# A change to a kernel

A Trainium2 kernel in Tile for eight cores. Each change is traced through the code before it is run; then its result is given, and at the end why.

## The inputs

From the reference program:

~~~python
D_MODEL = 1024
BATCH = 1
SEQ = 512
DEPTH = 1
SB_HEADS = 8
SB_HEAD_DIM = 64
SB_WIDTH = SB_HEADS * SB_HEAD_DIM
SB_BLOCK = 128
POOL_WINDOWS = (2, 4, 8, 16)
POOL_GROUPS = 4
POOL_GROUP_DIM = 64
POOL_WIDTH = POOL_GROUPS * POOL_GROUP_DIM
GM_GROUPS = 4
GM_GROUP_DIM = 64
GM_WIDTH = GM_GROUPS * GM_GROUP_DIM
GM_CHUNK = 128
N_BRANCH = 3
D_FF = 4 * D_MODEL
RMS_EPS = 1e-6
IN_SIZES = (SB_WIDTH, SB_WIDTH, SB_WIDTH, POOL_WIDTH, GM_WIDTH, GM_WIDTH, N_BRANCH * D_MODEL)
D_IN = sum(IN_SIZES)
IN_SPLITS = tuple(int(s) for s in np.cumsum(IN_SIZES)[:-1])
kernel_name = "hybrid_stickbreak_pool_gmlp_block"
_drawn_inputs = setup_float32
def setup_float32(seed: int = 0) -> dict:
    key = jax.random.key(0)
    ks = jax.random.split(key, 18)
    def nrm(k, shape, scale):
        return jax.random.normal(k, shape, jnp.float32) * scale
    def gain(k, shape):
        return 1.0 + 0.05 * jax.random.normal(k, shape, jnp.float32)
    return {
        "x": nrm(ks[0], (BATCH, SEQ, D_MODEL), 1.0),
        "w_in": nrm(ks[1], (DEPTH, D_MODEL, D_IN), D_MODEL ** -0.5),
        "w_pool": nrm(ks[2], (DEPTH, POOL_GROUPS, POOL_GROUP_DIM, POOL_GROUP_DIM), POOL_GROUP_DIM ** -0.5),
        "pool_scale": gain(ks[3], (DEPTH, POOL_WIDTH)),
        "gm_gain": gain(ks[4], (DEPTH, GM_WIDTH)),
        "w_spatial": nrm(ks[5], (DEPTH, GM_GROUPS, GM_CHUNK, GM_CHUNK), GM_CHUNK ** -0.5),
        "b_spatial": gain(ks[6], (DEPTH, GM_GROUPS, GM_CHUNK)),
        "w_br_sb": nrm(ks[7], (DEPTH, SB_WIDTH, D_MODEL), SB_WIDTH ** -0.5),
        "w_br_pool": nrm(ks[8], (DEPTH, POOL_WIDTH, D_MODEL), POOL_WIDTH ** -0.5),
        "w_br_gm": nrm(ks[9], (DEPTH, GM_WIDTH, D_MODEL), GM_WIDTH ** -0.5),
        "w_out": nrm(ks[10], (DEPTH, D_MODEL, D_MODEL), D_MODEL ** -0.5),
        "g_mix_pre": gain(ks[11], (DEPTH, D_MODEL)),
        "g_mix_post": gain(ks[12], (DEPTH, D_MODEL)),
        "g_ff_pre": gain(ks[13], (DEPTH, D_MODEL)),
        "g_ff_post": gain(ks[14], (DEPTH, D_MODEL)),
        "w_ff_in": nrm(ks[15], (DEPTH, D_MODEL, D_FF), D_MODEL ** -0.5),
        "w_ff_out": nrm(ks[16], (DEPTH, D_FF, D_MODEL), D_FF ** -0.5),
    }
def setup_float32(seed=0):
    import zlib
    import numpy as np
    out = dict(_drawn_inputs(seed))
    spreads = {}
    factors = {'gm_gain': 4.758, 'b_spatial': 3.078}
    for name, (base, spread) in spreads.items():
        noise = np.random.default_rng([zlib.crc32(name.encode()), seed]).standard_normal(out[name].shape)
        drawn = base * np.exp(spread * noise) if base else spread * noise
        out[name] = __import__('jax').numpy.asarray(drawn.astype(out[name].dtype))
    for name, factor in factors.items():
        out[name] = (out[name] * factor).astype(out[name].dtype)
    return out
def setup_inputs():
    return {k: jnp.asarray(v).astype(jnp.bfloat16) for k, v in setup_float32(0).items()}
~~~

## The kernel

This version passes the check below.

~~~python
import numpy as np
import ml_dtypes
from concourse import mybir, bass
from concourse import replica_groups as rg
BF = mybir.dt.bfloat16
F32 = mybir.dt.float32
AF = mybir.ActivationFunctionType
OP = mybir.AluOpType
ET = mybir.EngineType
GROUPS = [list(range(8))]
EPS = 1e-6
S8 = ("core_a", "core_b", "hbm")
LNSET = "natural_log_exp_and_others"
GESET = "gelu_apprx_tanh_and_others"
RSSET = "abs_reciprocal_sqrt_and_small"
def input_shard_spec():
    return {
        "x": (None, S8, None),
        "w_spatial": (None, None, "hbm", None),
        "b_spatial": (None, None, "hbm"),
        "w_br_sb": (None, None, S8),
        "w_br_pool": (None, None, S8),
        "w_br_gm": (None, None, S8),
        "w_out": (None, S8, None),
        "w_ff_in": (None, None, S8),
        "w_ff_out": (None, S8, None),
    }
def pool_bands():
    b = np.zeros((2, 80, 4, 64), np.float32)
    for v in range(2):
        for g in range(4):
            w = 2 ** (g + 1)
            for t in range(64):
                n = min(t + 1, w) if v == 0 else w
                b[v, t + 17 - w:t + 17, g, t] = 1.0 / n
                b[v, t + 16, g, t] -= 1.0
    return b.astype(ml_dtypes.bfloat16)
def kernel(tc, ins, outs):
    nc = tc.nc
    with tc.sbuf_pool(name="sb", bufs=1) as sb, tc.psum_pool(name="ps", bufs=1) as pp:
        with tc.manual_schedule(engines={ET.PE, ET.Activation, ET.DVE, ET.SP}):
            body(tc, nc, ins, outs[0], sb, pp)
def body(tc, nc, ins, out, sb, pp):
    V, A, G, T, SP = nc.vector, nc.scalar, nc.gpsimd, nc.tensor, nc.sync
    def bank(i, shape, dt=F32):
        return pp.tile(shape, dt, tag=f"b{i}", name=f"b{i}")
    def st(shape, dt, name):
        return sb.tile(shape, dt, name=name)
    def mm(out, lhsT, rhs, start, stop):
        return T.matmul(out, lhsT, rhs, start=start, stop=stop, skip_group_check=True)
    def after(load, dep):
        tc.add_manual_dep(load.ins, dep.ins.name, mybir.DependencyInfo(mybir.DependencyClass.Sync, mybir.DependencyReason.DATA), reason="order")
    def gather(dst, src, pat, stream, **kw):
        with tc.collective(replica_groups=GROUPS, shared_outs=[dst], sems=1, stream=stream) as cc:
            inc = cc.remote_dma_broadcast_einops(dst, src, remote_sem=cc.sems[0], **pat, **kw)
            cc.wait_inc(cc.sems[0], inc, acquire=[dst])
        return cc.last_trigger
    gr1 = st([8, 128], BF, "gr1")
    A.dma_start(out=gr1[:], in_=ins["g_mix_pre"][0].rearrange("(k p) -> k p", p=128))
    A.preload_act_table_set(RSSET)
    xs = st([64, 1024], BF, "xs")
    SP.dma_start(out=xs[:], in_=ins["x"][0])
    wr = ins["w_in"][0].rearrange("(k p) n -> p k n", p=128)
    wqk = st([128, 8, 128], BF, "wqk")
    wv = st([128, 8, 64], BF, "wv")
    wuv = st([128, 8, 512], BF, "wuv")
    SP.dma_start(out=wuv[:, 0:4], in_=wr[:, 0:4, 1792:2304])
    SP.dma_start(out=wuv[:, 4:8], in_=wr[:, 4:8, 1792:2304])
    pid = nc.partition_id()
    SP.dma_start(out=wqk[:, :, 0:64], in_=wr[:, :, bass.ds(pid * 64, 64)])
    SP.dma_start(out=wqk[:, :, 64:128], in_=wr[:, :, bass.ds(pid * 64 + 512, 64)])
    gr = st([20, 128], BF, "gr")
    for i, nm in enumerate(("g_mix_post", "g_ff_pre")):
        SP.dma_start(out=gr[8 * i:8 * i + 8], in_=ins[nm][0].rearrange("(k p) -> k p", p=128))
    for i, nm in enumerate(("pool_scale", "gm_gain")):
        SP.dma_start(out=gr[16 + 2 * i:18 + 2 * i], in_=ins[nm][0].rearrange("(k p) -> k p", p=128))
    wsp = st([64, 4, 128], BF, "wsp")
    bd = st([128, 2, 128], BF, "bd")
    bb = st([128, 2, 64], BF, "bb")
    ident = st([128, 128], BF, "ident")
    dum = st([128, 512], BF, "dum")
    V.memset(dum[:], 0.0)
    pdum = bank(4, [128, 512])
    def dummies(n, b=None):
        p = pdum if b is None else bank(b, [128, 512])
        for i in range(n):
            mm(p[:], dum[:, 0:128], dum[:], True, True)
    G.memset(ident[:], 0.0)
    G.affine_select(out=ident[:], in_=ident[:], compare_op=OP.not_equal, fill=1.0, base=0, pattern=[[-1, 128]], channel_multiplier=1)
    epst = st([128, 1], F32, "epst")
    V.memset(epst[:], 4 * EPS)
    negm = st([128, 128], BF, "negm")
    G.memset(negm[:], 0.0)
    G.affine_select(out=negm[:], in_=negm[:], compare_op=OP.is_gt, fill=-1e30, base=0, pattern=[[1, 128]], channel_multiplier=-1)
    negu = st([128, 128], BF, "negu")
    G.memset(negu[:], -1.0)
    G.affine_select(out=negu[:], in_=negu[:], compare_op=OP.is_ge, fill=0.0, base=0, pattern=[[-1, 128]], channel_multiplier=1)
    causal = st([64, 192], BF, "causal")
    G.memset(causal[:], 1.0)
    G.affine_select(out=causal[:], in_=causal[:], compare_op=OP.is_ge, fill=0.0, base=-64, pattern=[[1, 192]], channel_multiplier=-1)
    nones = st([128, 128], BF, "nones")
    V.memset(nones[:], -1.0)
    ones = st([128, 128], BF, "ones")
    V.memset(ones[:], 1.0)
    hT = st([128, 8, 528], BF, "hT")
    V.memset(hT[:, :, 0:16], 0.0)
    qT = st([128, 512], BF, "qT")
    kT = st([128, 512], BF, "kT")
    vz = st([128, 4, 128], BF, "vz")
    ss2 = st([64, 2], F32, "ss2")
    scr = st([64, 1024], BF, "scr")
    A.activation(scr[:, 0:512], xs[:, 0:512], AF.Square, accum_out=ss2[:, 0:1])
    V.scalar_tensor_tensor(out=scr[:, 512:1024], in0=xs[:, 512:1024], scalar=1.0 / 1024, in1=xs[:, 512:1024], op0=OP.mult, op1=OP.mult, accum_out=ss2[:, 1:2])
    pg1 = bank(1, [128, 8], BF)
    dummies(3)
    T.transpose(pg1[:], gr1[:], ident[0:8, 0:8])
    g1 = st([128, 8], F32, "g1")
    V.tensor_scalar(out=ss2[:, 1:2], in0=ss2[:, 1:2], scalar1=EPS, scalar2=None, op0=OP.add)
    eps1 = st([64, 1], F32, "eps1")
    V.memset(eps1[:], EPS)
    rsx = st([64, 1], F32, "rsx")
    A.activation(rsx[:], ss2[:, 0:1], AF.Abs_reciprocal_sqrt, bias=ss2[:, 1:2], scale=1.0 / 1024)
    A.preload_act_table_set(GESET)
    pw = bank(6, [64, 2, 4, 64], BF)
    V.tensor_copy(g1[:], pg1[:])
    dg = st([64, 64], BF, "dg")
    V.tensor_scalar(out=dg[:], in0=ident[0:64, 0:64], scalar1=rsx[:], scalar2=None, op0=OP.mult)
    px = [bank(b, [128, 4, 64]) for b in (0, 7)]
    for k in range(8):
        mm(px[k // 4][:, k % 4], xs[:, 128 * k:128 * k + 128], dg[:], True, True)
    dummies(1)
    hsr = st([128, 8, 64], BF, "hsr")
    for c in range(4):
        s = slice(2 * c, 2 * c + 2)
        ev1 = V.tensor_tensor(hsr[:, s], px[c // 2][:, 2 * (c % 2):2 * (c % 2) + 2], g1[:, s].unsqueeze(2).to_broadcast([128, 2, 64]), OP.mult)
        trig = gather(hT[:, s, 16:528], hsr[:, s], dict(repeat="R p k f -> S p k (R f)"), f"h{c}")
    ev = st([128, 8, 256], BF, "ev")
    V.memset(qT[64:128], 0.0)
    V.memset(kT[64:128], 0.0)
    V.memset(bd[:], 0.0)
    V.memset(vz[:], 0.0)
    wp = st([128, 8, 256], BF, "wp")
    after(SP.dma_start(out=wv[:], in_=wr[:, :, bass.ds(pid * 64 + 1024, 64)]), ev1)
    SP.dma_start(out=wsp[:], in_=ins["w_spatial"][0].rearrange("g t p -> t g p"))
    SP.dma_start(out=wp[:], in_=wr[:, :, 1536:1792])
    for h in range(2):
        SP.dma_start(out=bb[64 * h:64 * h + 64],
                     in_=ins["b_spatial"][0].rearrange("(t h) s -> h t s", h=2)[h].partition_broadcast(64))
        SP.dma_start(out=bd[64 * h:64 * h + 64, :, 64 * h:64 * h + 64],
                     in_=ins["w_pool"][0].rearrange("(t h) c d -> h c t d", h=2)[h])
    pband = st([80, 4, 64], BF, "pband")
    bands = nc.inline_tensor(pool_bands())
    SP.dma_start(out=pband[:], in_=bands[bass.ds((pid + 7) // 8, 1)].rearrange("v s g t -> s (v g) t"))
    wg = st([128, 3, 8, 128], BF, "wg")
    hp = st([128, 8, 80], BF, "hp")
    with tc.issue_after(trig.ins):
        G.tensor_copy(hp[:, :, 16:80], hsr[:])
    puv = bank(2, [128, 128 + 256])
    pu, pvv = puv[:, 0:128], puv[0:64, 128:384]
    mm(pu[:, 0:64], wuv[:, 0, 0:128], hsr[:, 0], True, False)
    for k in range(8):
        mm(pvv, hsr[:, k], wuv[:, k, 256:512], False, k == 7)
    for k in range(8):
        for t in range(2):
            if k or t:
                mm(pu[:, 64 * t:64 * t + 64], wuv[:, k, 128 * t:128 * t + 128], hsr[:, k], False, k == 7)
    pgv = bank(5, [128, 20], BF)
    T.transpose(pgv[:], gr[:], ident[0:20, 0:20])
    pxo = bank(1, [128, 8, 64], BF)
    for k in range(8):
        T.transpose(pxo[:, k], xs[:, 128 * k:128 * k + 128], ident[0:64, 0:64])
    gu = st([128, 128], F32, "gu")
    gvv = st([64, 256], F32, "gvv")
    A.activation(gvv[:], pvv, AF.Gelu_apprx_tanh)
    A.activation(gu[:], pu, AF.Gelu_apprx_tanh)
    A.preload_act_table_set(LNSET)
    sv = st([64, 1], F32, "sv")
    scv = st([64, 256], F32, "scv")
    V.scalar_tensor_tensor(out=scv[:], in0=gvv[:], scalar=1.0, in1=gvv[:], op0=OP.mult, op1=OP.mult, accum_out=sv[:])
    rsv = st([64, 1], F32, "rsv")
    A.activation(rsv[:], sv[:], AF.Ln, bias=eps1[:], scale=1.0 / 256)
    A.activation(rsv[:], rsv[:], AF.Exp, scale=-0.5)
    pq = [bank(7, [128, 256]), bank(0, [128, 256])]
    order = [(k, i) for k in range(6) for i in (1, 0)] + [(6, 1), (7, 1), (6, 0), (7, 0)]
    for k, i in order:
        mm(pq[i][:], wqk[:, k], hT[:, k, 16 + 256 * i:272 + 256 * i], k == 0, k == 7)
    A.activation(qT[0:64, 256:512], pq[1][0:64], AF.Copy, scale=0.125)
    A.activation(kT[0:64, 256:512], pq[1][64:128], AF.Copy)
    V.tensor_copy(kT[0:64, 0:256], pq[0][64:128])
    kev = V.tensor_scalar(out=qT[0:64, 0:256], in0=pq[0][0:64], scalar1=0.125, scalar2=None, op0=OP.mult)
    vn = st([64, 256], BF, "vn")
    vop = V.tensor_scalar(out=vn[:], in0=gvv[:], scalar1=rsv[:], scalar2=None, op0=OP.mult)
    vpn = st([64, 256], BF, "vpn")
    with tc.collective(replica_groups=GROUPS, shared_outs=[vpn[:]], sems=1, stream="vn") as cc:
        for arm in tc.SwitchCoreId([ET.Pool]):
            rank = arm.logical % 8
            other = rg.logical_to_physical_core_id(arm.logical - rank + (rank ^ 1), arm.node_id_4)
            peer = rg.CoreAddress.from_physical(other)
            cc.remote_dma(vpn[:], vn[:], remote_sem=cc.sems[0], pid=peer.pnc, routing_id=peer.rid,
                          dma_engine_mask=rg.get_dma_mask_from_physical(arm.pa.phys, other))
            cc.wait_inc(cc.sems[0], rg.get_dma_mask_from_physical(other, arm.pa.phys).bit_count(), acquire=[vpn[:]])
    V.tensor_copy(hp[:, :, 0:16], hT[:, :, bass.ds(pid * 64, 16)])
    after(SP.dma_start(out=wg[:, 2], in_=wr[:, :, bass.ds(pid * 128 + 2304 + 2048, 128)]), vop)
    gvec = st([128, 20], F32, "gvec")
    V.tensor_copy(gvec[:], pgv[:])
    gpost, g2, psc, gmgain = gvec[:, 0:8], gvec[:, 8:16], gvec[:, 16:18], gvec[:, 18:20]
    xo = st([128, 8, 64], BF, "xo")
    V.tensor_copy(xo[:], pxo[:])
    gpg2 = st([128, 8], F32, "gpg2")
    V.tensor_tensor(gpg2[:], gpost, g2, OP.mult)
    xg2 = st([128, 8, 64], F32, "xg2")
    G.tensor_tensor(xg2[:], xo[:], g2.unsqueeze(2).to_broadcast([128, 8, 64]), OP.mult)
    units = {0: [(2, 256, 512, 0), (3, 384, 512, 256)],
             1: [(1, 256, 512, 0), (0, 256, 512, 256)],
             2: [(0, 0, 256, 0), (1, 128, 256, 256)]}
    width = {0: 384, 1: 512, 2: 384}
    z = {}
    E = st([128, 3, 512], F32, "E")
    L = st([128, 3, 512], BF, "L")
    at = st([128, 3, 512], BF, "at")
    for b in range(3):
        z[b] = bank(3 + b, [128, width[b]])
        first = True
        for (j, t0, t1, o) in units[b]:
            mm(z[b][:, o:o + t1 - t0], kT[:, 128 * j:128 * j + 128], qT[:, t0:t1], first, False)
            first = False
            if t0 <= 128 * j < t1:
                oo = o + 128 * j - t0
                mm(z[b][:, oo:oo + 128], ident[:], negm[:], False, False)
    def softplus(b):
        w = width[b]
        A.activation(E[:, b, 0:w], z[b][:], AF.Exp)
        A.activation(E[:, b, 0:w], E[:, b, 0:w], AF.Ln, bias=1.0)
        return V.scalar_tensor_tensor(out=L[:, b, 0:w], in0=E[:, b, 0:w], scalar=44.0, in1=z[b][:], op0=OP.min, op1=OP.max)
    def prob(b):
        A.activation(at[:, b, 0:width[b]], z[b][:], AF.Exp)
    wvp = bank(1, [128, 4, 64])
    for n in range(4):
        for k in range(8):
            mm(wvp[:, n], hT[:, k, 16 + 128 * n:144 + 128 * n], wv[:, k], n == 0 and k == 0, k == 7)
    wst = st([64, 2, 4, 64], BF, "wst")
    softplus(0)
    V.tensor_copy(vz[:, :, 0:64], wvp[:])
    after(SP.dma_start(out=wg[:, 0], in_=wr[:, :, bass.ds(pid * 128 + 2304, 128)]), kev)
    SP.dma_start(out=wg[:, 1], in_=wr[:, :, bass.ds(pid * 128 + 2304 + 1024, 128)])
    mm(z[0][:, 256:384], negu[:], L[:, 0, 256:384], False, True)
    mm(z[0][:, 128:256], nones[:], L[:, 0, 256:384], False, False)
    mm(z[0][:, 0:256], negu[:], L[:, 0, 0:256], False, True)
    for m in range(2):
        for g in range(4):
            T.transpose(pw[:, m, g], wsp[:, g, 64 * m:64 * m + 64], ident[0:64, 0:64])
    softplus(1)
    for m, own, c in ((0, pid % 2, 64), (1, (pid + 1) % 2, (pid % 2) * 128)):
        V.tensor_tensor(wst[:, m], pw[:, bass.ds(own, 1)].rearrange("p o g t -> p (o g) t"), causal[:, bass.ds(c, 64)].unsqueeze(1).to_broadcast([64, 4, 64]), OP.mult)
    softplus(2)
    prob(0)
    ppl = bank(0, [80, 256])
    def pproj(k0, k1):
        for k in range(k0, k1):
            mm(ppl[:], hp[:, k], wp[:, k], k == 0, k == 7)
    pproj(0, 4)
    for (o, own) in ((0, False), (256, True)):
        mm(z[1][:, o + 128:o + 256], nones[:], L[:, 0, 256:384], False, False)
        mm(z[1][:, o:o + 256], nones[:], L[:, 0, 0:256], False, False)
        if own:
            mm(z[1][:, o:o + 256], nones[:], L[:, 1, 0:256], False, False)
        mm(z[1][:, o:o + 256], negu[:], L[:, 1, o:o + 256], False, True)
    prob(1)
    pproj(4, 8)
    pmx = bank(2, [128, 2, 64])
    for g in range(4):
        q = slice(64 * (g % 2), 64 * (g % 2) + 64)
        for m in range(2):
            mm(pmx[q, g // 2], (vn, vpn)[m][:, 64 * g:64 * g + 64], wst[:, m, g], g < 2 and m == 0, m == 1)
    gm_ = st([128, 2, 64], F32, "gm_")
    gmt = st([128, 2, 64], BF, "gmt")
    V.tensor_tensor(gm_[:], pmx[:], gmgain.unsqueeze(2).to_broadcast([128, 2, 64]), OP.mult)
    V.tensor_tensor(gm_[:], gm_[:], bb[:], OP.add)
    V.tensor_tensor(gmt[:].rearrange("p t f -> p (t f)"), gm_[:].rearrange("p t f -> p (t f)"), gu[:], OP.mult)
    opg = st([128, 4, 512], BF, "opg")
    gather(opg[:, 2:4], gmt[:], dict(repeat="R p t f -> S p t (R f)"), "gm")
    P = st([80, 256], BF, "P")
    pmb = st([128, 2, 64], BF, "pmb")
    mm(z[2][:, 256:384], negu[:], L[:, 2, 256:384], False, True)
    mm(z[2][:, 128:256], nones[:], L[:, 2, 256:384], False, False)
    mm(z[2][:, 0:256], negu[:], L[:, 2, 0:256], False, True)
    prob(2)
    A.preload_act_table_set(GESET)
    def halves(ap):
        return ap.rearrange("p k (r h f) -> p k h r f", h=2, f=32)
    hTv = halves(hT[:, :, 16:528])
    th = st([128, 2, 3, 256], BF, "th")
    sg = st([128, 3, 256], F32, "sg")
    mg = st([128, 2, 3, 256], BF, "mg")
    mT = st([128, 2, 256], BF, "mT")
    pg, br = {}, {}
    def gate(hf, b, bk, ks=(0, 8)):
        if ks[0] == 0:
            pg[hf, b] = bank(bk, [128, 8, 32])
        for k in range(*ks):
            mm(pg[hf, b][:], wg[:, b, k], hTv[:, k, hf], k == 0, k == 7)
        if ks[1] == 8:
            p = pg[hf, b][:].rearrange("p r f -> p (r f)")
            if hf == 0:
                A.activation(th[:, hf, b], p, AF.Tanh, scale=0.5)
            else:
                A.activation(sg[:, b], p, AF.Exp, scale=-1.0)
    def sigmoid(b, part=None):
        if part != 1:
            A.activation(sg[:, b], sg[:, b], AF.Ln, bias=1.0)
        if part != 0:
            A.activation(th[:, 1, b], sg[:, b], AF.Exp, scale=-1.0)
    po = bank(1, [128, 512])
    oT = st([64, 512], BF, "oT")
    osb = st([128, 4, 512], BF, "osb")
    pat_o = dict(repeat="R (p c) f -> S (R p) c f", sizes={"c": 4})
    mm(po[:, 256:512], vz[:, 2], at[:, 0, 0:256], True, False)
    mm(po[:, 384:512], vz[:, 3], at[:, 0, 256:384], False, False)
    mm(po[:, 256:512], vz[:, 1], at[:, 1, 0:256], False, False)
    mm(po[:, 256:512], vz[:, 0], at[:, 1, 256:512], False, True)
    oev0 = V.tensor_copy(oT[:, 256:512], po[0:64, 256:512])
    V.tensor_copy(P[:], ppl[:])
    gather(osb[:, :, 256:512], oT[:, 256:512], pat_o, "oa")
    gate(0, 2, 6, (0, 4))
    mm(po[:, 0:256], vz[:, 0], at[:, 2, 0:256], False, False)
    mm(po[:, 128:256], vz[:, 1], at[:, 2, 256:384], False, True)
    oev = V.tensor_copy(oT[:, 0:256], po[0:64, 0:256])
    gather(osb[:, :, 0:256], oT[:, 0:256], pat_o, "ob")
    pwin = bank(2, [128, 2, 64])
    for g in range(4):
        mm(pwin[64 * (g % 2):64 * (g % 2) + 64, g // 2], P[:, 64 * g:64 * g + 64], pband[:, g], g < 2, True)
    V.tensor_copy(pmb[:], pwin[:])
    gate(0, 2, 6, (4, 8))
    pl = bank(2, [128, 2, 64])
    for t in range(2):
        mm(pl[:, t], bd[:, t], pmb[:, t], t == 0, True)
    plm = st([128, 2, 64], BF, "plm")
    ple = V.tensor_tensor(plm[:], pl[:], psc.unsqueeze(2).to_broadcast([128, 2, 64]), OP.mult)
    gather(opg[:, 0:2], plm[:], dict(repeat="R p t f -> S p t (R f)"), "pl")
    wbs = st([128, 4, 128], BF, "wbs")
    wbp = st([128, 4, 128], BF, "wbp")
    wo = st([128, 1024], BF, "wo")
    gfb = st([128, 256], BF, "gfb")
    SP.dma_start(out=wbp[:, 2:4], in_=ins["w_br_gm"][0].rearrange("(t p) n -> p t n", p=128))
    SP.dma_start(out=wbs[:], in_=ins["w_br_sb"][0].rearrange("(P c) n -> P c n", c=4))
    after(SP.dma_start(out=wbp[:, 0:2], in_=ins["w_br_pool"][0].rearrange("(t p) n -> p t n", p=128)), oev)
    after(SP.dma_start(out=wo[:], in_=ins["w_out"][0]), ple)
    gfsrc = ins["g_ff_post"][0].rearrange("(q c) -> q c", q=4)
    SP.dma_start(out=gfb[:], in_=gfsrc.partition_broadcast(32))
    w1 = st([128, 8, 512], BF, "w1")
    w2 = st([128, 4, 1024], BF, "w2")
    w1r = ins["w_ff_in"][0].rearrange("(k p) n -> p k n", p=128)
    w2r = ins["w_ff_out"][0].rearrange("(m p) n -> p m n", p=128)
    def load_w1(ks, dep):
        for k in ks:
            ld = SP.dma_start(out=w1[:, 2 * k:2 * k + 2], in_=w1r[:, 2 * k:2 * k + 2])
            if k == ks[0]:
                after(ld, dep)
    def load_w2(ks, dep=None):
        for k in ks:
            ld = SP.dma_start(out=w2[:, k], in_=w2r[:, k])
            if dep is not None and k == ks[0]:
                after(ld, dep)
    load_w1((0, 1), ple)
    quad = st([128, 128], F32, "quad")
    qtab = nc.inline_tensor(np.kron(np.eye(32), np.ones((4, 4))).astype(np.float32))
    SP.dma_start(out=quad[:], in_=qtab[:])
    osv, opv = halves(osb[:]), halves(opg[:])
    def branch(hf, b, bk):
        br[hf, b] = bank(bk, [128, 8, 32])
        nk = 4 if b == 0 else 2
        for k in range(nk):
            lhs = wbs[:, k] if b == 0 else wbp[:, 2 * (b - 1) + k]
            rhs = osv[:, k, hf] if b == 0 else opv[:, 2 * (b - 1) + k, hf]
            mm(br[hf, b][:], lhs, rhs, k == 0, k == nk - 1)
    def gating(hf, b):
        V.scalar_tensor_tensor(out=mg[:, hf, b], in0=th[:, hf, b], scalar=1.0 if hf == 0 else 2.0, in1=br[hf, b][:].rearrange("p r f -> p (r f)"),
                               op0=OP.add if hf == 0 else OP.mult, op1=OP.mult)
    def merge(hf):
        gating(hf, 2)
        gating(hf, 0)
        V.tensor_tensor(mg[:, hf, 2], mg[:, hf, 2], mg[:, hf, 0], OP.add)
        gating(hf, 1)
        V.tensor_tensor(mT[:, hf], mg[:, hf, 1], mg[:, hf, 2], OP.add)
    yo = st([128, 2, 8, 256], BF, "yo")
    ry = st([128, 2, 8, 8, 32], BF, "ry")
    a2a = dict(rearrange="R p n (S f) -> S p R n f")
    sq = st([128, 2, 8, 32], BF, "sq")
    yg = st([128, 2, 8, 32], F32, "yg")
    ygg = st([128, 2, 8, 32], F32, "ygg")
    rs = st([128, 2, 32], F32, "rs")
    hs = st([128, 2, 8, 32], BF, "hs")
    h2 = st([128, 2, 8, 256], BF, "h2")
    py, pss = {}, {}
    def yproj(hf, banks):
        for i in range(4):
            pn = bank(banks[i], [128, 2, 256])
            for n in (2 * i, 2 * i + 1):
                mm(pn[:, n % 2], wo[:, 128 * n:128 * n + 128], mT[:, hf], n % 2 == 0, True)
            ns = slice(2 * i, 2 * i + 2)
            if i % 2 == 0:
                A.activation(yo[:, hf, ns], pn[:], AF.Copy)
            else:
                e = V.tensor_copy(yo[:, hf, ns], pn[:])
            gather(ry[:, hf, :, ns], yo[:, hf, ns], a2a, f"y{hf}{i}")
        return e
    def ysum(hf, i, bk, cs=(0, 1)):
        if cs[0] == 0:
            py[hf, i] = bank(bk, [128, 4, 32])
        for c in cs:
            for r in range(8):
                mm(py[hf, i][:, 2 * c:2 * c + 2], ident[:], ry[:, hf, r, 4 * i + 2 * c:4 * i + 2 * c + 2], c == 0 and r == 0, r == 7)
        if cs[-1] == 0:
            return
        h = slice(4 * i, 4 * i + 4)
        A.activation(sq[:, hf, h], py[hf, i][:], AF.Square)
        V.tensor_tensor(ygg[:, hf, h], py[hf, i][:], gpg2[:, h].unsqueeze(2).to_broadcast([128, 4, 32]), OP.mult)
    yt = st([128, 4, 8, 32], BF, "yt")
    yt2 = st([128, 2, 8, 32], BF, "yt2")
    ys = st([128, 8, 32], F32, "ys")
    def ysum_v(i, level):
        h = slice(4 * i, 4 * i + 4)
        py[1, i] = ys[:, h]
        if level == 0:
            V.tensor_tensor(yt[:, :, h], ry[:, 1, 0:4, h], ry[:, 1, 4:8, h], OP.add)
        elif level == 1:
            V.tensor_tensor(yt2[:, :, h], yt[:, 0:2, h], yt[:, 2:4, h], OP.add)
        else:
            V.tensor_tensor(ys[:, h], yt2[:, 0, h], yt2[:, 1, h], OP.add)
    def ysq(hf, i):
        h = slice(4 * i, 4 * i + 4)
        A.activation(sq[:, hf, h], py[hf, i], AF.Square)
    def ystat(hf, bk):
        pss[hf] = bank(bk, [128, 32])
        for n in range(8):
            mm(pss[hf][:], ones[:], sq[:, hf, n], n == 0, n == 7)
        if hf == 0:
            A.activation(rs[:, hf], pss[hf][:], AF.Ln, bias=epst[:], scale=1.0 / 1024)
            A.activation(rs[:, hf], rs[:, hf], AF.Exp, scale=-0.5)
        else:
            A.activation(rs[:, hf], pss[hf][:], AF.Abs_reciprocal_sqrt, bias=epst[:], scale=1.0 / 1024)
    def hidden(hf):
        if hf == 1:
            V.tensor_tensor(ygg[:, 1], ys[:], gpg2[:].unsqueeze(2).to_broadcast([128, 8, 32]), OP.mult)
        f = slice(32 * hf, 32 * hf + 32)
        rsb = rs[:, hf].unsqueeze(1).to_broadcast([128, 4, 32])
        halves2 = [[(0, 2), (2, 4)], [(4, 8)]] if hf == 0 else [[(0, 4)], [(4, 8)]]
        for i, pieces in enumerate(halves2):
            s = slice(4 * i, 4 * i + 4)
            V.tensor_tensor(ygg[:, hf, s], ygg[:, hf, s], rsb, OP.mult)
            for c0, c1 in pieces:
                s = slice(c0, c1)
                V.tensor_tensor(hs[:, hf, s], ygg[:, hf, s], xg2[:, s, f], OP.add)
                gather(h2[:, hf, s], hs[:, hf, s], dict(repeat="R p k f -> S p k (R f)"), f"d{hf}{c0}")
    x2 = st([128, 2, 2, 32, 4], BF, "x2")
    x2n = st([128, 2, 256], BF, "x2n")
    s2 = st([128, 2], F32, "s2")
    ev2 = st([128, 2], F32, "ev2")
    v2 = st([128, 2], F32, "v2")
    scr2 = st([128, 256], F32, "scr2")
    def residual(hf, E):
        f = slice(32 * hf, 32 * hf + 32)
        rsb = rs[:, hf].unsqueeze(1).to_broadcast([128, 8, 32])
        for i in range(2):
            h = slice(4 * i, 4 * i + 4)
            E.tensor_tensor(yg[:, hf, h], py[hf, i][:] if hf == 0 else py[hf, i], gpost[:, h].unsqueeze(2).to_broadcast([128, 4, 32]), OP.mult)
        G.tensor_tensor(yg[:, hf], yg[:, hf], rsb, OP.mult)
        G.tensor_tensor(x2[:, hf].rearrange("p j f q -> p q j f"), yg[:, hf].rearrange("p (q j) f -> p q j f", j=2), xo[:, :, f].rearrange("p (q j) f -> p q j f", j=2), OP.add)
    def xnat(hf, bk):
        xnat_t(hf, bk)
        V.tensor_copy(x2n[:, hf], px2[hf][:].rearrange("p j f -> p (j f)"))
    px2 = {}
    def xnat_t(hf, bk):
        px2[hf] = bank(bk, [128, 2, 128], BF)
        for j in range(2):
            T.transpose(px2[hf][:, j], x2[:, hf, j].rearrange("p f q -> p (f q)"), ident[:])
    hid = st([128, 2, 4, 256], BF, "hid")
    rl = st([128, 2, 4, 256], BF, "rl")
    ph = {}
    def ff1(hf, b, hooks=()):
        w = 4 // len(b)
        ph[hf] = [bank(i, [128, w, 256]) for i in b]
        order = [(k, m) for mp in range(2) for k in range(8) for m in (2 * mp, 2 * mp + 1)] if hf == 0 else [(k, m) for k in range(4) for m in range(4)] + [(k, m) for mp in range(len(b)) for k in range(4, 8) for m in range(w * mp, w * mp + w)]
        hooks = dict(hooks)
        for i, (k, m) in enumerate(order):
            mm(ph[hf][m // w][:, m % w], w1[:, k, 128 * m:128 * m + 128], h2[:, hf, k], k == 0 and m % w == 0, k == 7)
            if i + 1 in hooks:
                hooks[i + 1]()
    def relu(hf, i):
        relu_a(hf, i)
        relu_v(hf, i)
    def relu_a(hf, i):
        w = 4 // len(ph[hf])
        A.activation(rl[:, hf, w * i:w * i + w], ph[hf][i][:], AF.Relu)
    def relu_v(hf, i):
        w = 4 // len(ph[hf])
        V.tensor_tensor(hid[:, hf, w * i:w * i + w], rl[:, hf, w * i:w * i + w], rl[:, hf, w * i:w * i + w], OP.mult)
    gate(0, 0, 7)
    branch(0, 2, 3)
    gate(0, 1, 0, (0, 4))
    branch(0, 0, 4)
    gate(0, 1, 0, (4, 8))
    A.preload_act_table_set(LNSET)
    branch(0, 1, 5)
    merge(0)
    gate(1, 2, 1, (0, 6))
    dep = yproj(0, (2, 6, 7, 0))
    load_w1((2, 3), dep)
    load_w2((0, 1))
    gate(1, 2, 1, (6, 8))
    sigmoid(2)
    gate(1, 0, 3)
    ysum(0, 0, 4, (0,))
    ysum(0, 0, 4, (1,))
    sigmoid(0)
    gate(1, 1, 5, (0, 2))
    ysum(0, 1, 2, (0,))
    ysum(0, 1, 2, (1,))
    branch(1, 2, 1)
    gate(1, 1, 5, (2, 3))
    ystat(0, 0)
    gating(1, 2)
    branch(1, 0, 7)
    hidden(0)
    gate(1, 1, 5, (3, 8))
    gating(1, 0)
    G.tensor_tensor(mg[:, 1, 2], mg[:, 1, 2], mg[:, 1, 0], OP.add)
    branch(1, 1, 6)
    dummies(2, 0)
    sigmoid(1)
    A.preload_act_table_set(RSSET)
    gating(1, 1)
    V.tensor_tensor(mT[:, 1], mg[:, 1, 1], mg[:, 1, 2], OP.add)
    def hook0():
        dep = yproj(1, (3, 5, 1, 6))
        load_w2((2, 3), dep)
        residual(0, V)
    ff1(0, (7, 0), ((8, hook0), (16, lambda: relu_a(0, 0))))
    ysum_v(0, 0)
    relu_v(0, 0)
    ysum_v(1, 0)
    for level in (1, 2):
        for i in range(2):
            ysum_v(i, level)
    relu_a(0, 1)
    ysq(1, 0)
    ysq(1, 1)
    relu_v(0, 1)
    yp0 = st([128, 2, 8, 32, 4], BF, "yp0")
    yp1 = st([128, 2, 2, 8, 16, 4], BF, "yp1")
    rec0 = st([128, 2, 8, 128], BF, "rec0")
    rec1 = st([128, 2, 8, 2, 64], BF, "rec1")
    pf = {}
    sf = st([128, 2, 2], F32, "sf")
    fg = st([128, 2, 2, 128], F32, "fg")
    ff = st([128, 2], F32, "ff")
    e2e = dict(rearrange="R p (S x) -> S p R x")
    def collect(stream, evs):
        others = [e[sl, 1:8] for e, sl in evs]
        with tc.collective(replica_groups=GROUPS, shared_outs=others, sems=len(evs), stream=stream) as cc:
            for arm in tc.SwitchCoreId([ET.Pool]):
                rank = arm.logical % 8
                node = arm.node_id_4
                def phys(r):
                    return rg.logical_to_physical_core_id(arm.logical - rank + r, node)
                if rank:
                    peer = rg.CoreAddress.from_physical(phys(0))
                    mask = rg.get_dma_mask_from_physical(arm.pa.phys, phys(0))
                    for (e, sl), sem in zip(evs, cc.sems):
                        cc.remote_dma(e[sl, rank], e[sl, 0], remote_sem=sem, pid=peer.pnc, routing_id=peer.rid,
                                      dma_engine_mask=mask)
                else:
                    cc.wait_entry_barrier(synchronizes=others)
                    total = sum(rg.get_dma_mask_from_physical(phys(r), arm.pa.phys).bit_count() for r in range(1, 8))
                    for o, sem in zip(others, cc.sems):
                        cc.wait_inc(sem, total, acquire=[o])
    ov = out[0].rearrange("(r h s) (q j) -> h (s q) r j", r=8, h=2, q=4)
    ALL = slice(0, 128)
    def evac(eng, dst, pn, f):
        o, i = dst.rearrange("p s f q -> p q s f"), pn[:].rearrange("p q (s f) -> p q s f", f=f)
        if eng is V:
            return V.tensor_copy(o, i)
        else:
            return A.activation(o, i, AF.Copy)
    def ff2a(j, banks, engs, hook=None):
        pn = [bank(b, [128, 2, 256]) for b in banks]
        order = [(qp, m) for mp in range(2) for qp in range(2) for m in (2 * mp, 2 * mp + 1)] if j == 0 else [(qp, m) for qp in range(2) for m in range(4)]
        for qp, m in order:
            for q in range(2):
                n = 4 * qp + 2 * q + j
                mm(pn[qp][:, q], w2[:, m, 128 * n:128 * n + 128], hid[:, 0, m], m == 0 and q == 0, m == 3)
            if hook and (qp, m) == (1, 1):
                hook()
            if m == 3:
                evac(engs[qp], yp0[:, j, :, :, 2 * qp:2 * qp + 2], pn[qp], 32)
        return gather(rec0[:, j], yp0[:, j].rearrange("p s f q -> p (s f q)"), e2e, f"e{j}")
    def ff2b_mm(c, j, pn, b, w, ms):
        for m in ms:
            for q in range(w):
                n = 2 * (b * w + q) + j
                mm(pn[:, q], w2[:, m, 128 * n:128 * n + 128], hid[:, 1, m].rearrange("p (r f) -> p r f", f=32)[:, :, 16 * c:16 * c + 16],
                   m == 0 and q == 0, m == 3)
    def ff2b_send(c, j):
        return gather(rec1[:, j, :, c], yp1[:, c, j].rearrange("p s f q -> p (s f q)"), e2e, f"e{c}{j}")
    evacs = []
    def ff2b(c, j, banks, engs):
        w = 4 // len(banks)
        for b in range(len(banks)):
            pn = bank(banks[b], [128, w, 128])
            ff2b_mm(c, j, pn, b, w, range(4))
            evacs.append(evac(engs[b], yp1[:, c, j, :, :, b * w:b * w + w], pn, 16))
        return ff2b_send(c, j)
    fs1 = st([128, 2, 4, 128], BF, "fs1")
    fs = st([128, 2, 2, 128], BF, "fs")
    def ffpre(j):
        V.tensor_tensor(fs1[:, j], rec0[:, j, 0:4], rec0[:, j, 4:8], OP.add)
        V.tensor_tensor(fs[:, j], fs1[:, j, 0:2], fs1[:, j, 2:4], OP.add)
    def ffacc(p, sl, src, first=True, rs=(0, 8)):
        for r in range(*rs):
            mm(p[sl], src[:, r], ident[:], first and r == 0, r == 7)
    def ffsq(hf, sl, p, j0, j1):
        A.activation(scr2[sl, 0:128 * (j1 - j0)], p, AF.Square, accum_out=sf[sl, hf, j1 - 1:j1])
        V.tensor_tensor(fg[sl, hf, j0:j1].rearrange("p j c -> p (j c)"), p, gfb[sl, 128 * j0:128 * j1], OP.mult)
    def sq2(hf):
        A.activation(scr2[:], x2n[:, hf], AF.Square, accum_out=s2[:, hf:hf + 1])
    def stat2(hf, bk):
        h = slice(hf, hf + 1)
        ps2 = bank(bk, [128, 1])
        mm(ps2[:], quad[:], s2[:, h], True, True)
        V.tensor_scalar(out=v2[:, h], in0=ps2[:], scalar1=1.0 / 1024, scalar2=EPS, op0=OP.mult, op1=OP.add)
    def stat2e(hf):
        h = slice(hf, hf + 1)
        V.scalar_tensor_tensor(out=ev2[:, h], in0=v2[:, h], scalar=EPS, in1=v2[:, h], op0=OP.mult, op1=OP.mult)
    def final0(hf, sl, bk, js, dst):
        psf = bank(bk, [128, 1])
        for j in js:
            mm(psf[sl], quad[sl, sl], sf[sl, hf, j:j + 1], j == js[0], j == js[-1])
        A.activation(ff[sl, hf:hf + 1], psf[sl], AF.Abs_reciprocal_sqrt, bias=ev2[sl, hf:hf + 1], scale=1.0 / 1024)
        V.scalar_tensor_tensor(out=dst[sl, 0], in0=fg[sl, hf].rearrange("p j i -> p (j i)"), scalar=ff[sl, hf:hf + 1], in1=x2n[sl, hf], op0=OP.mult, op1=OP.add)
    def store(hf, e, sl, q):
        return q.dma_start(out=ov[hf, sl], in_=e[sl])
    C0, C1 = slice(0, 64), slice(64, 128)
    qpid = nc.partition_id([ET.SP, ET.Activation])
    def hook1():
        xnat_t(0, 4)
        ystat(1, 2)
        A.activation(x2n[:, 0], px2[0][:].rearrange("p j f -> p (j f)"), AF.Copy)
        hidden(1)
    ff2a(0, (1, 6), (A, V), hook1)
    sq2(0)
    last = ff2a(1, (3, 5), (A, V))
    stat2(0, 4)
    stat2e(0)
    residual(1, G)
    def hook2():
        relu(1, 1)
        p0 = bank(6, [128, 2, 128])
        for j in range(2):
            for r in range(2):
                mm(p0[:, j], fs[:, j, r], ident[:], j == 0 and r == 0, r == 1)
        ffsq(0, ALL, p0[:].rearrange("p j c -> p (j c)"), 0, 2)
    ff1(1, (7, 0, 1, 2), ((4, lambda: ffpre(0)), (16, lambda: ffpre(1)), (20, lambda: relu(1, 0)), (24, hook2), (28, lambda: relu(1, 2))))
    relu(1, 3)
    final0(0, ALL, 4, (1,), ev)
    with tc.issue_after(last.ins):
        collect("f0", [(ev, ALL)])
    pn0, pn1 = bank(3, [128, 4, 128]), bank(5, [128, 4, 128])
    ff2b_mm(0, 0, pn0, 0, 4, (0, 1, 2))
    ff2b_mm(0, 1, pn1, 0, 4, (0, 1, 2))
    ff2b_mm(0, 0, pn0, 0, 4, (3,))
    evac(V, yp1[:, 0, 0], pn0, 16)
    ff2b_send(0, 0)
    ff2b_mm(0, 1, pn1, 0, 4, (3,))
    evac(A, yp1[:, 0, 1], pn1, 16)
    ff2b_send(0, 1)
    xnat(1, 4)
    sq2(1)
    ff2b(1, 0, (0,), (V,))
    last = ff2b(1, 1, (1, 3, 5, 2), (A, V, A, V))
    evc = [st([128, 8, 256], BF, f"evc{c}") for c in range(2)]
    pa, pb, pc = bank(6, [128, 2, 128]), bank(0, [128, 128]), bank(4, [128, 128])
    for j in range(2):
        ffacc(pa[:, j], C0, rec1[:, j, :, 0], j == 0)
    ffsq(1, C0, pa[C0].rearrange("p j c -> p (j c)"), 0, 2)
    ffacc(pb, C1, rec1[:, 0, :, 1])
    stat2(1, 7)
    stat2e(1)
    ffsq(1, C1, pb[C1], 0, 1)
    ffacc(pc, C1, rec1[:, 1, :, 1], rs=(0, 6))
    final0(1, C0, 1, (1,), evc[0])
    ffacc(pc, C1, rec1[:, 1, :, 1], rs=(6, 8))
    ffsq(1, C1, pc[C1], 1, 2)
    final0(1, C1, 3, (0, 1), evc[1])
    with tc.issue_after(last.ins):
        collect("f1", [(evc[0], C0), (evc[1], C1)])
    with tc.If(qpid == 0):
        after(store(0, ev, ALL, SP), evacs[-2])
        store(1, evc[0], C0, SP)
        store(1, evc[1], C1, A)
~~~

## The check

Each version is built for the chip and then run in the instruction-level simulator with its race detector on. The run must end, and the outputs must be finite and agree with the reference within bounds. A version can fail by a data race, a semaphore race, a deadlock, NaN or inf, wrong values, a read of memory that it has not written, or a refusal by the build. The simulator fills memory that was never written with NaN and refuses most reads of bytes that still belong to an earlier tile. Tile gives a tile its slot at its first write; tiles of one tag take their slots in the order in which the code first writes them, while other ready work may be reordered; a deadlock over slots is found when the kernel is built.

## Change 1, to the kernel above

~~~diff
--- before.py
+++ after.py
@@ -362,8 +362,8 @@
             if dep is not None and k == ks[0]:
                 after(ld, dep)
     load_w1((0, 1), ple)
-    quad = st([128, 128], F32, "quad")
-    qtab = nc.inline_tensor(np.kron(np.eye(32), np.ones((4, 4))).astype(np.float32))
+    quad = st([128, 128], BF, "quad")
+    qtab = nc.inline_tensor(np.kron(np.eye(32), np.ones((4, 4))).astype(ml_dtypes.bfloat16))
     SP.dma_start(out=quad[:], in_=qtab[:])
     osv, opv = halves(osb[:]), halves(opg[:])
     def branch(hf, b, bk):
@@ -454,7 +454,7 @@
                 gather(h2[:, hf, s], hs[:, hf, s], dict(repeat="R p k f -> S p k (R f)"), f"d{hf}{c0}")
     x2 = st([128, 2, 2, 32, 4], BF, "x2")
     x2n = st([128, 2, 256], BF, "x2n")
-    s2 = st([128, 2], F32, "s2")
+    s2 = st([128, 2], BF, "s2")
     ev2 = st([128, 2], F32, "ev2")
     v2 = st([128, 2], F32, "v2")
     scr2 = st([128, 256], F32, "scr2")
@@ -551,7 +551,7 @@
     rec0 = st([128, 2, 8, 128], BF, "rec0")
     rec1 = st([128, 2, 8, 2, 64], BF, "rec1")
     pf = {}
-    sf = st([128, 2, 2], F32, "sf")
+    sf = st([128, 2, 2], BF, "sf")
     fg = st([128, 2, 2, 128], F32, "fg")
     ff = st([128, 2], F32, "ff")
     e2e = dict(rearrange="R p (S x) -> S p R x")
~~~

### Trace

1. The diff, hunk by hunk.
- Hunk 1: `quad` [128,128] and its table `qtab` go from F32 to BF. Touches the SP load and the stationary operand in `stat2` (banks 4, 7) and `final0` (banks 4, 1, 3).
- Hunk 2: `s2` [128,2] goes from F32 to BF. It is the `accum_out` of `sq2` and the moving operand in `stat2`.
- Hunk 3: `sf` [128,2,2] goes from F32 to BF. It is the `accum_out` of `ffsq` and the moving operand in `final0`.
No tag, bank, semaphore or index moves; no instruction is added or removed.

2. The load of `quad`. `SP.dma_start(out=quad[:], in_=qtab[:])`: does it become a casting DMA on the SP queue? The Trainium skill, "DMA: Bandwidth & Descriptors", allows a cast during DMA only from GpSimd. Source and destination both change to bf16, so no cast occurs. Rows are 256 bytes on 128 partitions. The entries are 0 and 1, exact in bf16. The load is traced before any read of `quad`.

3. Matmul operands. `mm(ps2[:], quad[:], s2[:, h], True, True)`: lhsT [128,128] bf16, rhs [128,1] bf16, output [128,1] F32. For hf=0 the rhs starts at byte 0, for hf=1 at byte 2; both are multiples of the 2-byte element. In `final0`, `quad[sl, sl]` and `sf[sl, hf, j:j + 1]` are both bf16; with C1 the operands and `psf[sl]` all start at partition 64. The byte offsets in `sf` are 2·(2·hf+j): 2 for (0,1), 4 for (1,0), 6 for (1,1). Both operands changed together, so no matmul mixes dtypes, and PSUM outputs stay 4-byte.

4. Who writes what is read. `ffsq` writes `sf[sl, hf, j1 - 1:j1]`.
- `ffsq(0, ALL, …, 0, 2)` writes (0,1) on all partitions; `final0(0, ALL, 4, (1,), ev)` reads (0,1).
- `ffsq(1, C0, …, 0, 2)` writes (1,1) on 0–63; `final0(1, C0, 1, (1,), …)` reads that.
- `ffsq(1, C1, pb[C1], 0, 1)` writes (1,0) and `ffsq(1, C1, pc[C1], 1, 2)` writes (1,1) on 64–127; `final0(1, C1, 3, (0, 1), …)` reads both, start on j=0, stop on j=1.
- `sq2(0)` precedes `stat2(0, 4)`; `sq2(1)` precedes `stat2(1, 7)`.
Every read element has its writer. Element (0,0) is never written and never read.

5. Shared words. Columns 0 and 1 of `s2` now share one 4-byte word, as do `sf` (1,0) and (1,1). Can the write of `s2[:, 1]` disturb `s2[:, 0]`? The Trainium skill, "PSUM — Partial Sum Buffer", states the whole-word replacement of narrow writes for PSUM; these tiles come from `sb.tile`. The bytes are disjoint, and each read follows its own write through Tile's dependency on the tile. No race arises here.

6. Values. bf16 keeps 8 significant bits, so rounding a finished sum costs at most 2^-8 relative, about 0.4 %. `s2` gives `v2 = sum/1024 + EPS`, then `ev2 = v2·EPS·v2`, which serves only as the bias of the reciprocal root: an epsilon-sized term, so its error is negligible. `sf` gives `ff` through a power of −1/2, halving the error to at most 0.2 %, less after four or eight partial sums add in fp32 PSUM. The result `dst` is bf16 already. The sums are finite and positive. If built, the values would likely stay within bounds.

7. The accumulator outputs. The two writers are
`A.activation(scr2[:], x2n[:, hf], AF.Square, accum_out=s2[:, hf:hf + 1])` and
`A.activation(scr2[sl, 0:128 * (j1 - j0)], p, AF.Square, accum_out=sf[sl, hf, j1 - 1:j1])`.
Each sums 128 or 256 squares along the free dimension. The Trainium skill, "ScalarE activation tables: per-element evaluation and per-set limits", says the fp32 results are added into the engine's accumulator; it does not state which dtypes the accumulator's destination may have. In the printed code both destinations are now 2-byte. The other `accum_out` tiles, `ss2` and `sv`, are F32, even where the main output `scr` is BF. The kernel contains no line that permits low-precision accumulation; `skip_group_check=True` concerns matmul groups only. A reduction written into bf16 is exactly the low-precision accumulation that the listed build refusals name as a check of the builder, and no printed line closes the suspicion. The check's own code is not printed.

8. Which comes first. In trace order `sq2(0)` follows `ff2a(0, (1, 6), (A, V), hook1)` and is the first bf16 `accum_out`; `ffsq` inside `hook2` comes later. Both are met while the kernel is built, before any simulation.

9. Weighing. Steps 2 to 5 close: no cast, legal operands, all reads written, no new race. Step 6 leaves a small rounding error, unlikely to fail alone. Step 7 stays open and is independent of the schedule. The forecast is a refusal by the build at `sq2(0)`, for accumulation into bf16 `s2`; should the builder accept it, a pass is the likeliest alternative.

Verdict before the run: the build refuses it (chance of passing: 27 in 100).

### Result

The version was refused by the build.

~~~text
ValueError: Not accumulating in float32! This might be a precision bug. Fix or silence `with nc.allow_low_precision(reason=...):`
~~~

## Trying a fix

Step 7 found this fault: the refusal "Not accumulating in float32!" fits the `accum_out` writes into bf16 `s2` and `sf`, likely first at `sq2(0)`. The repair supplies F32 accumulators and rounds each finished sum into the bf16 matmul operand, for both tiles.

~~~diff
--- before.py
+++ after.py
@@ -456,4 +456,5 @@
     x2n = st([128, 2, 256], BF, "x2n")
     s2 = st([128, 2], BF, "s2")
+    s2a = st([128, 2], F32, "s2a")
     ev2 = st([128, 2], F32, "ev2")
     v2 = st([128, 2], F32, "v2")
@@ -553,4 +554,5 @@
     pf = {}
     sf = st([128, 2, 2], BF, "sf")
+    sfa = st([128, 2, 2], F32, "sfa")
     fg = st([128, 2, 2, 128], F32, "fg")
     ff = st([128, 2], F32, "ff")
@@ -620,8 +622,10 @@
             mm(p[sl], src[:, r], ident[:], first and r == 0, r == 7)
     def ffsq(hf, sl, p, j0, j1):
-        A.activation(scr2[sl, 0:128 * (j1 - j0)], p, AF.Square, accum_out=sf[sl, hf, j1 - 1:j1])
+        A.activation(scr2[sl, 0:128 * (j1 - j0)], p, AF.Square, accum_out=sfa[sl, hf, j1 - 1:j1])
+        V.tensor_copy(sf[sl, hf, j1 - 1:j1], sfa[sl, hf, j1 - 1:j1])
         V.tensor_tensor(fg[sl, hf, j0:j1].rearrange("p j c -> p (j c)"), p, gfb[sl, 128 * j0:128 * j1], OP.mult)
     def sq2(hf):
-        A.activation(scr2[:], x2n[:, hf], AF.Square, accum_out=s2[:, hf:hf + 1])
+        A.activation(scr2[:], x2n[:, hf], AF.Square, accum_out=s2a[:, hf:hf + 1])
+        V.tensor_copy(s2[:, hf:hf + 1], s2a[:, hf:hf + 1])
     def stat2(hf, bk):
         h = slice(hf, hf + 1)
~~~

Both reductions end in F32, and `V.tensor_copy` rounds each finished sum before its matmul reads it, so `quad`, `s2` and `sf` stay bf16 together. The copies follow their producers in program order, so no cyclic wait arises. The two new tiles take less space than `quad` gave up. The remaining risk is the rounding of `sf`, at most about 0.2 % in `ff`, and a second refusal hidden behind the first. A pass is likely. Chance of passing: 86 in 100.

The patched version passed the check.

The run confirms that F32 accumulators with bf16 copies satisfy the build and that the values stay within bounds; the patched version was not run on a chip. The patch cures the fault for the check and keeps the bf16 `quad` matmuls. It gives up the direct write into the operands: six small DVE copies are added. Both sites were mended together, so neither was tested alone, and the run does not show which one raised the error.

## Why change 1 failed

The rule comes from the message: the builder refuses an activation whose `accum_out` destination is not float32, unless low precision is expressly allowed. In the original kernel an activation with the bf16 main output `scr` and the F32 `accum_out` tile `ss2` is accepted, and the patch alters in the two activations only the `accum_out` destination, from bf16 to F32. So for these activations the check goes by the dtype of the `accum_out` destination. Before the change, the F32 tiles `s2` and `sf` protected the same two activations.

On a chip. The build refuses this version, so no program exists and nothing reaches a chip.

The trace in hindsight. Step 7 decided it, and the run of the patched version bears it out: with F32 `accum_out` destinations the build accepts both activations.

Step 7's appeal to "the listed build refusals" has no printed support: the check above names only a refusal by the build and lists no kinds. Step 8's order, `sq2(0)` before `ffsq`, holds in the code, but the message names no instruction, so which one was met first remains likely only.

The pass agrees with steps 2 to 4 on the load, the operands and the written elements. It also settles, for the simulator, the doubt of step 6, since each finished sum is still rounded to bf16 before its matmul. For step 5 it shows no fault in the simulator where `V.tensor_copy` writes neighbouring bf16 columns of one word.

To carry over. When a change narrows a tile from F32 to bf16 to make a matmul's operands bf16, check whether any writer of that tile names it as `accum_out`. The builder refuses such an activation unless low precision is expressly allowed. Keep the accumulator F32 and round the finished sum into a separate bf16 operand.
